# Ordering between the top-64 selection bias and the sparse-attention softmax on the vector engine

A Trainium2 kernel in raw Bass, reviewed for correctness before it was run.

## The reference

~~~python
import jax, jax.numpy as jnp
from jax import lax
import numpy as np
import math
D_MODEL = 1024
BATCH = 1
SEQ = 256
DEPTH = 4
CHUNK = 64
QBLOCK = 128
ROPE_THETA = 10000.0
EPS = 1e-6
N_MIXERS = 3
N_A = (DEPTH + 2) // 3
N_B = (DEPTH + 1) // 3
N_C = DEPTH // 3
A_WIDTH = D_MODEL
CONV_WIDTH = 3
B_HEADS = 16
B_HEAD_DIM = 64
B_WIDTH = B_HEADS * B_HEAD_DIM
IDX_HEADS = 8
IDX_DIM = 64
IDX_ROPE_DIM = 32
TOPK_MAX = 256
B_IN_COLS = 4 * B_WIDTH + IDX_HEADS * IDX_DIM + IDX_DIM + IDX_HEADS
C_HEADS = 16
C_Q_LORA = 384
C_KV_LORA = 256
C_NOPE = 64
C_ROPE = 32
C_V = 64
C_QK = C_NOPE + C_ROPE
C_WIDTH = C_HEADS * C_V
C_IN_COLS = C_Q_LORA + C_KV_LORA + C_ROPE + C_WIDTH
def rmsnorm(x, g):
    xf = x.astype(jnp.float32)
    y = xf * lax.rsqrt(jnp.mean(xf * xf, axis=-1, keepdims=True) + EPS)
    return (y * g.astype(jnp.float32)).astype(x.dtype)
def rope(x, pos):
    d = x.shape[-1]
    half = d // 2
    inv = ROPE_THETA ** (-jnp.arange(half, dtype=jnp.float32) / half)
    ang = pos.astype(jnp.float32)[..., None] * inv
    cos = jnp.cos(ang)[:, :, None, :]
    sin = jnp.sin(ang)[:, :, None, :]
    xf = x.astype(jnp.float32)
    x1, x2 = xf[..., :half], xf[..., half:]
    out = jnp.concatenate([x1 * cos - x2 * sin, x2 * cos + x1 * sin], axis=-1)
    return out.astype(x.dtype)
def chunk_visible(q_pos, k_pos):
    return (k_pos // CHUNK)[None, :] <= (q_pos // CHUNK)[:, None]
def short_conv_mixer(xn, w_in, conv_w, conv_b, w_out):
    bg, cg, hv, z = jnp.split(xn @ w_in, 4, axis=-1)
    u = cg * hv
    y = lax.conv_general_dilated(
        u, conv_w[:, None, :].astype(u.dtype), window_strides=(1,),
        padding=[(CONV_WIDTH - 1, 0)], dimension_numbers=("NWC", "WIO", "NWC"),
        feature_group_count=A_WIDTH) + conv_b
    return (bg * y * jax.nn.silu(z)) @ w_out
def dsa_mixer(xn, positions, w_in, q_norm, k_norm, w_out):
    bsz, seq, _ = xn.shape
    cuts = np.cumsum([B_WIDTH, B_WIDTH, B_WIDTH, B_WIDTH, IDX_HEADS * IDX_DIM, IDX_DIM]).tolist()
    q, k, v, z, qi, ki, wi = jnp.split(xn @ w_in, cuts, axis=-1)
    q = rope(rmsnorm(q.reshape(bsz, seq, B_HEADS, B_HEAD_DIM), q_norm), positions)
    k = rope(rmsnorm(k.reshape(bsz, seq, B_HEADS, B_HEAD_DIM), k_norm), positions)
    v = v.reshape(bsz, seq, B_HEADS, B_HEAD_DIM)
    qi = qi.reshape(bsz, seq, IDX_HEADS, IDX_DIM)
    qi = jnp.concatenate([rope(qi[..., :IDX_ROPE_DIM], positions), qi[..., IDX_ROPE_DIM:]], axis=-1)
    ki = ki[:, :, None, :]
    ki = jnp.concatenate([rope(ki[..., :IDX_ROPE_DIM], positions), ki[..., IDX_ROPE_DIM:]], axis=-1)[:, :, 0, :]
    wi = wi * (IDX_HEADS ** -0.5 * IDX_DIM ** -0.5)
    topk = min(TOPK_MAX, seq // 4)
    nb = seq // QBLOCK
    scale = B_HEAD_DIM ** -0.5
    def blocks(t):
        return t.reshape((bsz * nb, QBLOCK) + t.shape[2:])
    bidx = jnp.repeat(jnp.arange(bsz, dtype=jnp.int32), nb)
    qstart = jnp.tile(jnp.arange(nb, dtype=jnp.int32) * QBLOCK, bsz)
    k_pos = jnp.arange(seq, dtype=jnp.int32)
    def attend(args):
        q_b, qi_b, w_b, b, q0 = args
        k_b, v_b, ki_b = k[b], v[b], ki[b]
        rel = jax.nn.relu(jnp.einsum("qhd,sd->qhs", qi_b, ki_b).astype(jnp.float32))
        score = jnp.einsum("qh,qhs->qs", w_b.astype(jnp.float32), rel)
        q_pos = q0 + jnp.arange(QBLOCK, dtype=jnp.int32)
        score = jnp.where(chunk_visible(q_pos, k_pos), score, -jnp.inf)
        top_val, top_idx = lax.top_k(score, topk)
        valid = jnp.isfinite(top_val)
        k_sel = k_b[top_idx]
        v_sel = v_b[top_idx]
        logits = jnp.einsum("qhd,qkhd->qhk", q_b, k_sel).astype(jnp.float32) * scale
        logits = jnp.where(valid[:, None, :], logits, -jnp.inf)
        p = jax.nn.softmax(logits, axis=-1).astype(v_sel.dtype)
        return jnp.einsum("qhk,qkhd->qhd", p, v_sel)
    o = lax.map(attend, (blocks(q), blocks(qi), blocks(wi), bidx, qstart))
    o = o.reshape(bsz, seq, B_WIDTH)
    return (o * jax.nn.silu(z)) @ w_out
def dense_chunk_attention(q, k, v, scale):
    bsz, seq, heads, dqk = q.shape
    nb = seq // QBLOCK
    qb = q.reshape(bsz, nb, QBLOCK, heads, dqk).transpose(1, 0, 2, 3, 4)
    starts = jnp.arange(nb, dtype=jnp.int32) * QBLOCK
    k_pos = jnp.arange(seq, dtype=jnp.int32)
    def attend(args):
        q_b, q0 = args
        logits = jnp.einsum("bqhd,bshd->bhqs", q_b, k).astype(jnp.float32) * scale
        mask = chunk_visible(q0 + jnp.arange(QBLOCK, dtype=jnp.int32), k_pos)
        logits = jnp.where(mask[None, None], logits, -jnp.inf)
        p = jax.nn.softmax(logits, axis=-1).astype(v.dtype)
        return jnp.einsum("bhqs,bshd->bqhd", p, v)
    o = lax.map(attend, (qb, starts))
    return o.transpose(1, 0, 2, 3, 4).reshape(bsz, seq, heads, v.shape[-1])
def mla_mixer(xn, positions, w_in, q_lat_norm, kv_lat_norm, w_uq, w_ukv, q_norm, k_norm, w_out):
    bsz, seq, _ = xn.shape
    cuts = np.cumsum([C_Q_LORA, C_KV_LORA, C_ROPE]).tolist()
    cq, ckv, kr, z = jnp.split(xn @ w_in, cuts, axis=-1)
    q = (rmsnorm(cq, q_lat_norm) @ w_uq).reshape(bsz, seq, C_HEADS, C_QK)
    kv = (rmsnorm(ckv, kv_lat_norm) @ w_ukv).reshape(bsz, seq, C_HEADS, C_NOPE + C_V)
    k_nope, v = kv[..., :C_NOPE], kv[..., C_NOPE:]
    k = jnp.concatenate([k_nope, jnp.broadcast_to(kr[:, :, None, :], (bsz, seq, C_HEADS, C_ROPE))], axis=-1)
    q = rmsnorm(q, q_norm)
    k = rmsnorm(k, k_norm)
    q = jnp.concatenate([q[..., :C_NOPE], rope(q[..., C_NOPE:], positions)], axis=-1)
    k = jnp.concatenate([k[..., :C_NOPE], rope(k[..., C_NOPE:], positions)], axis=-1)
    o = dense_chunk_attention(q, k, v, C_QK ** -0.5).reshape(bsz, seq, C_WIDTH)
    return (o * jax.nn.silu(z)) @ w_out
def first_inputs(seed: int = 0) -> dict:
    key = jax.random.key(seed)
    ks = iter(jax.random.split(key, 32))
    f32 = jnp.float32
    def dense(shape, fan_in):
        return jax.random.normal(next(ks), shape, f32) * fan_in ** -0.5
    def gain(shape):
        return 1.0 + 0.02 * jax.random.normal(next(ks), shape, f32)
    x = jax.random.normal(next(ks), (BATCH, SEQ, D_MODEL), f32)
    offset = jax.random.randint(next(ks), (BATCH,), 0, 64, dtype=jnp.int32) * CHUNK
    positions = offset[:, None] + jnp.arange(SEQ, dtype=jnp.int32)[None, :]
    return {
        "x": x,
        "positions": positions,
        "a_norm": gain((N_A, D_MODEL)),
        "a_w_in": dense((N_A, D_MODEL, 4 * A_WIDTH), D_MODEL),
        "a_conv_w": dense((N_A, CONV_WIDTH, A_WIDTH), CONV_WIDTH),
        "a_conv_b": 0.02 * jax.random.normal(next(ks), (N_A, A_WIDTH), f32),
        "a_w_out": dense((N_A, A_WIDTH, D_MODEL), A_WIDTH),
        "b_norm": gain((N_B, D_MODEL)),
        "b_w_in": dense((N_B, D_MODEL, B_IN_COLS), D_MODEL),
        "b_q_norm": gain((N_B, B_HEAD_DIM)),
        "b_k_norm": gain((N_B, B_HEAD_DIM)),
        "b_w_out": dense((N_B, B_WIDTH, D_MODEL), B_WIDTH),
        "c_norm": gain((N_C, D_MODEL)),
        "c_w_in": dense((N_C, D_MODEL, C_IN_COLS), D_MODEL),
        "c_q_lat_norm": gain((N_C, C_Q_LORA)),
        "c_kv_lat_norm": gain((N_C, C_KV_LORA)),
        "c_w_uq": dense((N_C, C_Q_LORA, C_HEADS * C_QK), C_Q_LORA),
        "c_w_ukv": dense((N_C, C_KV_LORA, C_HEADS * (C_NOPE + C_V)), C_KV_LORA),
        "c_q_norm": gain((N_C, C_QK)),
        "c_k_norm": gain((N_C, C_QK)),
        "c_w_out": dense((N_C, C_WIDTH, D_MODEL), C_WIDTH),
    }
def first_block(x, positions, a_norm, a_w_in, a_conv_w, a_conv_b, a_w_out,
              b_norm, b_w_in, b_q_norm, b_k_norm, b_w_out,
              c_norm, c_w_in, c_q_lat_norm, c_kv_lat_norm, c_w_uq, c_w_ukv, c_q_norm, c_k_norm, c_w_out):
    for i in range(DEPTH):
        kind, j = i % N_MIXERS, i // N_MIXERS
        if kind == 0:
            y = short_conv_mixer(rmsnorm(x, a_norm[j]), a_w_in[j], a_conv_w[j], a_conv_b[j], a_w_out[j])
        elif kind == 1:
            y = dsa_mixer(rmsnorm(x, b_norm[j]), positions, b_w_in[j], b_q_norm[j], b_k_norm[j], b_w_out[j])
        else:
            y = mla_mixer(rmsnorm(x, c_norm[j]), positions, c_w_in[j], c_q_lat_norm[j], c_kv_lat_norm[j],
                          c_w_uq[j], c_w_ukv[j], c_q_norm[j], c_k_norm[j], c_w_out[j])
        x = x + y
    return x
DEPTH_2 = 2
N_MIXERS_2 = 2
EXPAND = 2
D_INNER = EXPAND * D_MODEL
POOL_WINDOWS = (2, 4, 8, 16)
N_POOL_GROUPS = len(POOL_WINDOWS)
POOL_GROUP_DIM = D_INNER // N_POOL_GROUPS
SB_HEADS = 16
SB_QK_DIM = 64
SB_V_DIM = D_INNER // SB_HEADS
SB_QK_WIDTH = SB_HEADS * SB_QK_DIM
Q_BLOCK = 128
RMS_EPS = 1e-6
N_POOL_LAYERS = (DEPTH_2 + 1) // 2
N_SB_LAYERS = DEPTH_2 // 2
def rms_norm(x, g):
    x32 = x.astype(jnp.float32)
    inv = lax.rsqrt(jnp.mean(x32 * x32, axis=-1, keepdims=True) + RMS_EPS)
    return (x32 * inv * g.astype(jnp.float32)).astype(x.dtype)
def causal_pool_minus_self(u, window):
    S = u.shape[1]
    u32 = u.astype(jnp.float32)
    c = jnp.cumsum(u32, axis=1)
    c_shift = jnp.pad(c, ((0, 0), (window, 0), (0, 0)))[:, :S]
    count = jnp.minimum(jnp.arange(S) + 1, window).astype(jnp.float32)
    mean = (c - c_shift) / count[None, :, None]
    return (mean - u32).astype(u.dtype)
def pooling_mixer(u, w_in, w_group, scale, w_out):
    B, S, _ = u.shape
    proj = u @ w_in
    xb, z = jnp.split(proj, 2, axis=-1)
    xg = xb.reshape(B, S, N_POOL_GROUPS, POOL_GROUP_DIM)
    pooled = jnp.stack(
        [causal_pool_minus_self(xg[:, :, gi], w) for gi, w in enumerate(POOL_WINDOWS)],
        axis=2)
    mixed = jnp.einsum('bsgi,gio->bsgo', pooled, w_group).reshape(B, S, D_INNER)
    y = mixed * scale * jax.nn.silu(z)
    return y @ w_out
def stick_breaking_attention(q, k, v):
    S = q.shape[2]
    scale = 1.0 / math.sqrt(q.shape[-1])
    n_blocks = S // Q_BLOCK
    outs = []
    for bi in range(n_blocks):
        q_lo = bi * Q_BLOCK
        k_len = q_lo + Q_BLOCK
        qb = q[:, :, q_lo:q_lo + Q_BLOCK].astype(jnp.float32)
        kb = k[:, :, :k_len].astype(jnp.float32)
        vb = v[:, :, :k_len].astype(jnp.float32)
        z = jnp.einsum('bhqd,bhkd->bhqk', qb, kb) * scale
        q_pos = q_lo + jnp.arange(Q_BLOCK)
        k_pos = jnp.arange(k_len)
        mask = k_pos[None, :] < q_pos[:, None]
        log_beta = jax.nn.log_sigmoid(z)
        log_om = jnp.where(mask, jax.nn.log_sigmoid(-z), 0.0)
        later = lax.cumsum(log_om, axis=3, reverse=True) - log_om
        a = jnp.where(mask, jnp.exp(log_beta + later), 0.0)
        outs.append(jnp.einsum('bhqk,bhkd->bhqd', a, vb))
    return jnp.concatenate(outs, axis=2).astype(v.dtype)
def stick_breaking_mixer(u, w_in, w_out):
    B, S, _ = u.shape
    proj = u @ w_in
    q, k, v, z = jnp.split(
        proj, [SB_QK_WIDTH, 2 * SB_QK_WIDTH, 2 * SB_QK_WIDTH + D_INNER], axis=-1)
    q = q.reshape(B, S, SB_HEADS, SB_QK_DIM).transpose(0, 2, 1, 3)
    k = k.reshape(B, S, SB_HEADS, SB_QK_DIM).transpose(0, 2, 1, 3)
    v = v.reshape(B, S, SB_HEADS, SB_V_DIM).transpose(0, 2, 1, 3)
    o = stick_breaking_attention(q, k, v)
    o = o.transpose(0, 2, 1, 3).reshape(B, S, D_INNER)
    y = o * jax.nn.silu(z)
    return y @ w_out
def second_inputs(seed: int = 0) -> dict:
    key = jax.random.key(seed)
    ks = jax.random.split(key, 10)
    f32 = jnp.float32
    x = jax.random.normal(ks[0], (BATCH, SEQ, D_MODEL), f32)
    norm_g = 1.0 + 0.02 * jax.random.normal(ks[1], (DEPTH_2, D_MODEL), f32)
    pool_w_in = jax.random.normal(ks[2], (N_POOL_LAYERS, D_MODEL, 2 * D_INNER), f32) * D_MODEL ** -0.5
    pool_w = jax.random.normal(ks[3], (N_POOL_LAYERS, N_POOL_GROUPS, POOL_GROUP_DIM, POOL_GROUP_DIM), f32) * POOL_GROUP_DIM ** -0.5
    pool_scale = 1.0 + 0.02 * jax.random.normal(ks[4], (N_POOL_LAYERS, D_INNER), f32)
    pool_w_out = jax.random.normal(ks[5], (N_POOL_LAYERS, D_INNER, D_MODEL), f32) * D_INNER ** -0.5
    sb_w_in = jax.random.normal(ks[6], (N_SB_LAYERS, D_MODEL, 2 * SB_QK_WIDTH + 2 * D_INNER), f32) * D_MODEL ** -0.5
    sb_w_out = jax.random.normal(ks[7], (N_SB_LAYERS, D_INNER, D_MODEL), f32) * D_INNER ** -0.5
    norm_f = 1.0 + 0.02 * jax.random.normal(ks[8], (D_MODEL,), f32)
    return {"x": x, "norm_g": norm_g, "pool_w_in": pool_w_in, "pool_w": pool_w,
            "pool_scale": pool_scale, "pool_w_out": pool_w_out, "sb_w_in": sb_w_in,
            "sb_w_out": sb_w_out, "norm_f": norm_f}
def second_block(x, norm_g, pool_w_in, pool_w, pool_scale, pool_w_out, sb_w_in, sb_w_out, norm_f):
    h = x
    for i in range(DEPTH_2):
        u = rms_norm(h, norm_g[i])
        j = i // N_MIXERS_2
        if i % N_MIXERS_2 == 0:
            h = h + pooling_mixer(u, pool_w_in[j], pool_w[j], pool_scale[j], pool_w_out[j])
        else:
            h = h + stick_breaking_mixer(u, sb_w_in[j], sb_w_out[j])
    return rms_norm(h, norm_f)
def setup_inputs(seed=0):
    out = dict(first_inputs(seed))
    for name, value in second_inputs(seed + 1).items():
        if name != "x":
            out[name + "_2"] = value
    return out
def reference(
    x, positions, a_norm, a_w_in, a_conv_w, a_conv_b, a_w_out, b_norm, b_w_in, b_q_norm,
    b_k_norm, b_w_out, c_norm, c_w_in, c_q_lat_norm, c_kv_lat_norm, c_w_uq, c_w_ukv, c_q_norm,
    c_k_norm, c_w_out, norm_g_2, pool_w_in_2, pool_w_2, pool_scale_2, pool_w_out_2, sb_w_in_2,
    sb_w_out_2, norm_f_2,
):
    x = first_block(
        x, positions, a_norm, a_w_in, a_conv_w, a_conv_b, a_w_out, b_norm, b_w_in, b_q_norm,
        b_k_norm, b_w_out, c_norm, c_w_in, c_q_lat_norm, c_kv_lat_norm, c_w_uq, c_w_ukv,
        c_q_norm, c_k_norm, c_w_out,
    )
    return second_block(
        x, norm_g_2, pool_w_in_2, pool_w_2, pool_scale_2, pool_w_out_2, sb_w_in_2, sb_w_out_2,
        norm_f_2,
    )
_drawn_inputs = setup_inputs
def setup_inputs(seed=0):
    import zlib
    import numpy as np
    out = dict(_drawn_inputs(seed))
    spreads = {}
    factors = {'b_norm': 2.781,
     'b_q_norm': 8.0,
     'b_k_norm': 8.0,
     'c_norm': 8.0,
     'c_q_lat_norm': 8.0,
     'c_kv_lat_norm': 8.0,
     'c_q_norm': 8.0,
     'c_k_norm': 8.0,
     'norm_g_2': 4.042,
     'pool_scale_2': 7.192,
     'norm_f_2': 2.712}
    for name, (base, spread) in spreads.items():
        noise = np.random.default_rng([zlib.crc32(name.encode()), seed]).standard_normal(out[name].shape)
        drawn = base * np.exp(spread * noise) if base else spread * noise
        out[name] = __import__('jax').numpy.asarray(drawn.astype(out[name].dtype))
    for name, factor in factors.items():
        out[name] = (out[name] * factor).astype(out[name].dtype)
    return out
~~~

## The kernel before

This version failed with a data race:

~~~text
RaceCondition: Single-core race (core 0)
READ(pick_108) without proper synchronization with prior op WRITE(pick_108) which is DVE instruction #237, but this READ is only synchronized with DVE instructions through #236.
Prior Instruction I-2293 : DVE TensorScalarPtr wait:S[dve_chain]>=80 out=[dt.float32@pick_108_set+128:[[384, 128], [1, 256]]] in=[dt.float32@score_80_set+128:[[384, 128], [1, 256]], -200000000000000000000000000000000000000, -1000000000000000000000000000000] op0=AluOpType.is_gt reverse0=False op1=AluOpType.mult reverse1=False apply_transpose=False is_tensor_scalar_addr=False is_scalar_tensor_tensor=False is_tensor_tensor_scan=False negate_second_output=False  update:S[picked]++1
Current Instruction I-2301 : DVE TENSOR_TENSOR_REDUCE_ADD_MIN out=[dt.float32@work_115_set+128:[[2304, 128], [1, 256]], dt.float32@stat_114_set+1:[[16, 128], [1, 1]]] in=[dt.float32@aux_set+128:[[2048, 128], [1, 256]], dt.float32@pick_108_set+128:[[384, 128], [1, 256]], 300000000000000000000000000000000000000, -1] isa_opcode=174 verify=True op_name=TENSOR_TENSOR_REDUCE_ADD_MIN rd1_en=True subdim=0 shape=CustomDveShape.TTSS imm2=0.0 row=1 perf_max=0 stateful=False 
~~~

Parts that the change does not touch are left out, as marked.

~~~python
from contextlib import ExitStack
import numpy as np
import concourse.bass as bass
from concourse import mybir
F32 = mybir.dt.float32
F32R = mybir.dt.float32r
I32 = mybir.dt.int32
ACT = mybir.ActivationFunctionType
ALU = mybir.AluOpType
ds = bass.ds
P = 128
D = 1024
T = 256
NK = D // P
NT = T // P
SLOT = 4096
EPS = 1e-6
NEG = -1.0e30
HIDDEN = -1.0e38
TAKEN = -3.0e38
TOPK = 64
HEADS = 16
W384 = 384
MAGIC = 12582912.0
TWO_PI = (6.28125, 0.0019350051879882812, float(np.float32(2 * np.pi - 6.28125 - 0.0019350051879882812)))
PI_SAFE = 3.1415925
A0, B0, C0, A1, P0, S0, END = 0, 10, 22, 32, 42, 58, 74
G_A, G_CW, G_CB, G_B, G_C, G_N2, G_NF = 0, 16, 64, 80, 88, 96, 112
G_QL, G_KVL, G_BQ, G_BK, G_CQ, G_CK, G_PS = 120, 123, 125, 126, 127, 128, 129
G_COLS = 145
C_ID, C_ONE, C_TRI, C_IROW, C_COLS = 0, 128, 256, 384, 432
# ... lines 32 to 59 left out
def build(nc, a, out):
    ctx = ExitStack()
    with ctx:
# ... lines 63 to 117 left out
        G = put("G", [P, G_COLS])
# ... lines 119 to 139 left out
        acc = ctx.enter_context(nc.psum_tensor("acc", [P, 4, 512], F32))
        aux = ctx.enter_context(nc.psum_tensor("aux", [P, 4, 512], F32))
        sems = {}
        def sem(name):
            if name not in sems:
                sems[name] = ctx.enter_context(nc.semaphore(name))
# ... lines 146 to 188 left out
        TOKEN_UNITS = (B0, B0 + 2, B0 + 3, B0 + 4, B0 + 5)
        TOKEN_TILES = (32, 0, 8, 4, 12)
# ... lines 191 to 198 left out
        ORDER = (2, 3, 1, 0)
        POOL_UNITS = [("x", 0), ("z", 0), ("x", 1), ("mix", 0), ("z", 1), ("x", 2), ("mix", 1), ("z", 2), ("x", 3),
# ... lines 201 to 214 left out
        SPARSE_SPLITS = {first + q: (u, q) for first, u in ((2, B0 + 9), (8, B0 + 10), (12, B0 + 11)) for q in range(4)}
        MLA_SPLITS = {first + q: (u, q) for first, u in ((0, C0 + 7), (4, C0 + 8), (11, C0 + 9)) for q in range(4)}
        FILLERS = (("v", 1), ("z", 1), ("z", 2), ("v", 2), ("z", 3), ("v", 3))
        FILL = [(f, 4 * half, 4) for f in range(6) for half in range(2)]
        FILLED = (2, 4, 6, 8, 10, 12)
# ... lines 220 to 314 left out
        def _(act):
            me = Chain(act, sem("act_chain"))
            A = nc.scalar.activation
# ... lines 318 to 691 left out
        def _(dve):
            me = Chain(dve, sem("dve_chain"))
            V = nc.vector
            TT, TS, STT = V.tensor_tensor, V.tensor_scalar, V.scalar_tensor_tensor
# ... lines 696 to 771 left out
                dve.wait_ge(sem("r_psum"), m + 1)
                me.link(V.tensor_copy(r[:, :], aux[:, 1, 0:T]))
                if square:
                    TT(r2[:, :], r[:, :], r[:, :], ALU.mult).then_inc(sem("r2_ready"), 1)
            def two(ap):
                return ap.rearrange("p (n t) -> p n t", n=2)
            rb = r[:, :].rearrange("p (n t) -> p n t", n=1).broadcast_to([P, 2, T])
            def take(u, t, name, scale=None, s=None, space=acc):
                dve.wait_ge(unit_done, u + 1)
                for c in range(2):
                    src, dst = two(space[:, 2 * (u % 2 if s is None else s) + c, :]), arena[:, t + 2 * c:t + 2 * c + 2, :]
                    if scale is None:
                        ins = TT(dst, src, rb, ALU.mult)
                    else:
                        ins = STT(dst, src, scale, rb, ALU.mult, ALU.mult)
                ins.then_inc(sem(name), 1)
            dve.wait_ge(sem("ga_psum"), 1)
            me.link(V.tensor_copy(G[:, 0:16], acc[:, 3, 0:16]))
            renorm(0, G_A)
            token_squares(0)
            for q in range(4):
                first_quarter(1, q)
            dve.wait_ge(sem("g_psum"), 1)
            V.tensor_copy(G[:, 16:G_COLS], aux[:, 2, 16:G_COLS]).then_inc(sem("g_ready"), 1)
            dve.wait_ge(sem("g_ready"), 1)
            factor(0, square=True)
            def conv_layer(u0, j2, k):
                cgS, u0t, zr, bgr, sz, c1, g, yA = (arena[:, n, :] for n in (10, 11, 12, 13, 14, 15, 16, 17))
                w0 = G_CW + 24 * j2
                def col(n, j):
                    return G[:, ds(j + n, 1)]
                def step(b, j, u):
                    dve.wait_ge(unit_done, u + 1)
                    TT(zr, acc_tile(b, 3), r[:, :], ALU.mult).then_inc(sem("zr_ready"), 1)
                    dve.wait_ge(sem("cg_ready"), j + (8 * k + 1))
                    TT(u0t, cgS, acc_tile(b, 2), ALU.mult).then_inc(sem("u0_ready"), 1)
                    TT(bgr, acc_tile(b, 0), r[:, :], ALU.mult).then_inc(sem("acc_free"), 1)
                    dve.wait_ge(hi_ready, u * 2 + 5)
                    third = isinstance(u, int) and u == A0
                    split_half(b, 0, SLOT // 2, third)
                    dve.wait_ge(sem("u_ready"), j + (8 * k + 1))
                    me.link(TS(c1, upad[:, 2:T + 2], col(w0 + 16, j), col(G_CB + 8 * j2, j), ALU.mult, ALU.add))
                    me.link(STT(c1, upad[:, 1:T + 1], col(w0 + 8, j), c1, ALU.mult, ALU.add))
                    me.link(STT(c1, upad[:, 0:T], col(w0, j), c1, ALU.mult, ALU.add))
                    dve.wait_ge(hi_ready, u * 2 + 6)
                    split_half(b, SLOT // 2, SLOT, third)
                    dve.wait_ge(sem("gate_ready"), j + (8 * k + 1))
                    TT(yA, c1, g, ALU.mult).then_inc(sem("y_ready"), 1)
                for b in range(2):
                    step(b, b, u0 + b)
                with dve.Fori(1, 4) as i:
                    me.enter(i, 1, 6)
                    for b in range(2):
                        step(b, i * 2 + b, i * 2 + (u0 + b))
                me.leave(3)
            conv_layer(A0, 0, 0)
            split(A0 + 10)
            renorm(1, G_B)
            split(B0 + 1)
            factor(1, spread=False, log=True)
            split_quarter(B0 + 2, 0)
            split_quarter(B0 + 2, 1)
            dve.wait_ge(sem("tab_ready"), 12)
            def token_turn(e):
                for j in (2 * e, 2 * e + 1):
                    t, n = j % 2, 16 if e == 0 else 32
                    dve.wait_ge(sem("tok_raw"), j + 1)
                    if j >= 2:
                        dve.wait_ge(sem("tok_done"), j - 1)
                    raw, turn = by_head(raw_slot(j)), by_head(turn_slot(j))
                    sin = idx_tab[:, 1, t, :] if e == 0 else qk_tab[:, 1 - e % 2, 1, t, :]
                    TT(turn[:, :, 0:n], raw[:, :, n:2 * n], over_heads(sin[:, 0:n]), ALU.mult)
                    TT(turn[:, :, n:2 * n], raw[:, :, 0:n], over_heads(sin[:, n:2 * n]), ALU.mult)\
                        .then_inc(sem("tok_turn"), 1)
            def token_sums(e):
                for j in (2 * e, 2 * e + 1):
                    c = HEADS * (j % 2) + 8 * (e // 3)
                    dve.wait_ge(sem("tok_square"), j - 1)
                    V.tensor_reduce(hf[:, 0, 1 - e % 2, c:c + 8], by_head(square_slot(j)), mybir.AxisListType.X, ALU.add)\
                        .then_inc(sem("square_used"), 1)
            def half_mean(g):
                dve.wait_ge(sem("square_used"), 4 * g + 4)
                TS(half_heads(0, g), half_heads(0, g), 1 / 64, EPS, ALU.mult, ALU.add).then_inc(sem("hmB_ready"), 1)
            def half_factor(g):
                dve.wait_ge(sem("hrB_ready"), g + 1)
                me.link(newton(half_heads(1, g), half_heads(0, g), half_heads(2, g)))
                q = fqB.rearrange("p (t g h) -> p t g h", t=NT, g=2)[:, :, g, :]
                nq = nf[:, :].rearrange("p (t g h) -> p t g h", t=NT, g=2)[:, :, g, :]
                me.link(TS(q, q, 64 ** -0.5, None, ALU.mult))
                TS(nq, q, -1.0, None, ALU.mult).then_inc(sem("hfB_ready"), 1)
            split(B0 + 2, (1,))
            token_turn(0)
            split(B0 + 3, (0,))
            spread_copy(1)
            dve.wait_ge(sem("ki_raw"), 2)
            me.link(TS(wi[:, :, :], wi[:, :, :], float(8 ** -0.5 * 64 ** -0.5), None, ALU.mult))
            TT(ki_b[:, :, 0:16], kis[:, :, 16:32], idx_tab[:, 1, :, 0:16], ALU.mult)
            me.link(TT(ki_b[:, :, 16:32], kis[:, :, 0:16], idx_tab[:, 1, :, 16:32], ALU.mult))
            me.link(TT(kis[:, :, 0:32], kis[:, :, 0:32], idx_tab[:, 0, :, :], ALU.mult))
            me.link(TT(kis[:, :, 0:32], kis[:, :, 0:32], ki_b[:, :, :], ALU.add))
            V.tensor_copy(kis[:, :, 64:P], kis[:, :, 0:64]).then_inc(sem("ki_done"), 1)
            split(B0 + 3, (1,))
            split(B0 + 4, (0,))
            token_turn(1)
            split(B0 + 4, (1,))
            token_sums(1)
            token_turn(2)
            for h in range(8):
                dve.wait_ge(sem("idx_relu"), h + 1)
                for t, (lo, hi) in enumerate(((0, P), (P, W384))):
                    w, src = wi[:, t, h:h + 1], relu[h % 2]
                    if h == 0:
                        ins = TS(score[:, lo:hi], src[:, lo:hi], w, None, ALU.mult)
                    else:
                        ins = STT(score[:, lo:hi], src[:, lo:hi], w, score[:, lo:hi], ALU.mult, ALU.add)
                    if t == 0:
                        ins.then_inc(sem("idx_half"), 1)
                    else:
                        ins.then_inc(sem("idx_used"), 1)
                dve.wait_ge(sem("idx_half"), h + 1)
                dve.wait_ge(sem("idx_used"), h + 1)
                if h == 2:
                    split(B0 + 5, (0,))
                if h == 4:
                    token_sums(2)
                    half_mean(0)
                if h == 6:
                    split(B0 + 5, (1,))
            half_factor(0)
            def top64(lo, hi):
                s = score[:, lo:hi]
                me.link(STT(s, mask[:, lo:hi], HIDDEN / NEG, s, ALU.mult, ALU.add))
                for _ in range(TOPK // 8):
                    me.link(V.max(top8[:, :], s))
                    me.link(V.match_replace(s, top8[:, :], s, TAKEN))
                TS(pick[:, lo:hi], s, (HIDDEN + TAKEN) / 2, NEG, ALU.is_gt, ALU.mult).then_inc(sem("picked"), 1)
            dve.wait_ge(sem("mask_in"), 16)
            top64(0, P)
            split(B0 + 6, (0,))
            token_turn(3)
            token_sums(3)
            split(B0 + 6, (1,))
            split(B0 + 7, (0,))
            token_turn(4)
            token_sums(4)
            half_mean(1)
            split(B0 + 7, (1,))
            half_factor(1)
            split(B0 + 8, (0,))
            top64(P, W384)
            split(B0 + 8, (1,))
            take(B0 + 7, 24, "z_raw")
            def gate(t, z0, o, n, gates):
                dve.wait_ge(sem("pv_done"), n)
                dve.wait_ge(sem("z_ready"), gates)
                dve.wait_ge(sem("yl_ready"), gate_n[0])
                TT(ytmp[:, :], o, arena[:, z0 + t, :], ALU.mult).then_inc(sem("y_ready"), 1)
                gate_n[0] += 1
            gate_n = [8]
            def softmax_heads(layer, bias, z0):
                h0 = HEADS * layer
                for i in range(HEADS + 4):
                    if layer == 0 and i == 10:
                        take(B0 + 9, 28, "z_raw")
                    if layer == 1 and i == 9:
                        take(C0 + 7, 44, "z_raw")
                    if i >= 5 and i % 2:
                        t = (i - 5) // 2
                        gate(t, z0, acc[:, 0, T * (t % 2):T * (t % 2) + T], h0 + 2 * t + 2, 2 * layer + 1 + t // 4)
                    if i < HEADS:
                        (L, st), S = logit_buf(i), aux[:, i % 2, :]
                        dve.wait_ge(sem("s_psum"), h0 + i + 1)
                        if i >= 4:
                            dve.wait_ge(sem("pt_psum"), h0 + i - 3)
                        for n, (lo, hi) in enumerate(((0, P), (P, W384))):
                            ins = V.tensor_tensor_reduce(L[:, lo:hi], S[:, lo:hi], bias[:, lo:hi], -1.0, 3.0e38,
                                                         ALU.add, ALU.min, st[:, n:n + 1])
                        me.link(ins)
                        by = fqB.rearrange("p (t h) -> p h t", t=NT)[:, i, :]
                        TT(st[:, 0:2], st[:, 0:2], by, ALU.mult).then_inc(sem("logits"), 1)
                    if 1 <= i <= HEADS:
                        h = i - 1
                        dve.wait_ge(sem("exp_ready"), 2 * (h0 + h) + 2)
                        L, st = logit_buf(h)
                        me.link(V.reciprocal(st[:, 2:4], st[:, 2:4]))
                        for n, (lo, hi) in enumerate(((0, P), (P, W384))):
                            ins = TS(L[:, lo:hi], L[:, lo:hi], st[:, 2 + n:3 + n], None, ALU.mult)
                        ins.then_inc(sem("p_ready"), 1)
                    if layer == 0 and i == 10:
                        dve.wait_ge(lo_ready, 2 * (B0 + 9) + 2)
                    if layer == 0 and 8 <= i - 2 < 14:
                        split_quarter(*SPARSE_SPLITS[i - 2])
                    if layer == 1 and i < 2:
                        turn_copy(13 + 2 * i)
                    if layer == 1 and i == 1:
                        q_factor(1)
                    if layer == 1 and i == 6:
                        dve.wait_ge(lo_ready, 2 * (C0 + 7) + 2)
                    if layer == 1 and i - 2 in MLA_SPLITS and 4 <= i - 2 < 13:
                        split_quarter(*MLA_SPLITS[i - 2])
            softmax_heads(0, pick, 24)
            dve.wait_ge(lo_ready, 2 * (B0 + 11) + 2)
            split(C0)
            renorm(2, G_C)
            split(C0 + 1)
            def turn_copy(i):
                dve.wait_ge(sem("head_turned"), i + 1)
                dst, gain = turn_out(i)
                TS(dst, heads96(turn_bank(i)), G[0:96, gain:gain + 1], None, ALU.mult).then_inc(sem("turn_out_v"), 1)
            def latent_low(n):
                gain = G_KVL + n - 3 if n >= 3 else G_QL + n
                STT(yl[:, n, :], aux_tile(n - 3) if n >= 3 else acc_tile(1, n), G[:, gain:gain + 1],
                    yh[:, n, :].bitcast(F32), ALU.mult, ALU.subtract).then_inc(sem("latl_ready"), 1)
            split(C0 + 2, (0,))
            factor(2, spread=False, log=True)
            dve.wait_ge(sem("rt_ready"), 3)
            me.link(TT(rr[:, :], rT[:, 4:6], rT[:, 4:6], ALU.mult))
            split(C0 + 2, (1,))
            dve.wait_ge(sem("lat_sq"), 8)
            me.link(STT(krc[:, :], lss[:, 2:4], 1 / 96, rr[:, :], ALU.mult, ALU.mult))
            me.link(TS(krc[:, :], krc[:, :], EPS, None, ALU.add))
            me.link(TT(lss[:, 4:6], lss[:, 4:6], lss[:, 6:8], ALU.add))
            me.link(STT(lms[:, 0:2], lss[:, 0:2], 1 / 256, rr[:, :], ALU.mult, ALU.mult))
            me.link(STT(lms[:, 2:4], lss[:, 4:6], 1 / 384, rr[:, :], ALU.mult, ALU.mult))
            TS(lms[:, :], lms[:, :], EPS, None, ALU.add).then_inc(sem("lat_ms"), 1)
            spread_copy(2)
            dve.wait_ge(sem("lat_root"), 1)
            me.link(newton(lfac[:, :], lms[:, :], lscr[:, :]))
            for n in (0, 2):
                ins = TT(lfac[:, n:n + 2], lfac[:, n:n + 2], rT[:, 4:6], ALU.mult)
            ins.then_inc(sem("lat_f"), 1)
            dve.wait_ge(sem("lat_f"), 1)
            TS(lat[:, 1, 384:640], acc[:, 1, 48:304], lfac[:, 1:2], None, ALU.mult)
            TS(krs[:, 1, :], acc[:, 1, 304:336], rT[:, 5:6], None, ALU.mult)
            TS(lat[:, 1, 336:384], acc[:, 1, 0:48], lfac[:, 3:4], None, ALU.mult)
            TS(lat[:, 1, 0:336], acc[:, 3, 0:336], lfac[:, 3:4], None, ALU.mult).then_inc(sem("lat_v"), 1)
            split(C0 + 3, (0,))
            dve.wait_ge(sem("lath_ready"), 2)
            latent_low(3)
            latent_low(4)
            split(C0 + 3, (1,))
            take(C0 + 2, 40, "z_raw", s=1, space=aux)
            dve.wait_ge(sem("lath_ready"), 5)
            for n in range(3):
                latent_low(n)
            split(C0 + 4)
            def k_factor(g):
                dve.wait_ge(sem("k_root"), g + 1)
                newton(c_heads(1, 1, g), c_heads(0, 1, g), c_heads(2, 1, g)).then_inc(sem("k_factor"), 1)
            def q_factor(g):
                dve.wait_ge(sem("q_root"), g + 1)
                q = c_heads(1, 0, g)
                me.link(newton(q, c_heads(0, 0, g), c_heads(2, 0, g)))
                me.link(TS(q, q, 96 ** -0.5, None, ALU.mult))
                TS(nf[:, :].rearrange("p (t g h) -> p t g h", t=NT, g=2)[:, :, g, :], q, -1.0, None, ALU.mult)\
                    .then_inc(sem("q_factor"), 1)
                dve.wait_ge(sem("q_factor"), g + 1)
            for c in range(4):
                name, count = kv_signal(2 * c + 1)
                dve.wait_ge(sem(name), count)
                src = c_bank(2 * c + 1).rearrange("p (h d) -> p h d", d=128)
                h = 4 * (c % 2)
                V.tensor_copy(kfull[2 * (c // 2) + 1][:, h:h + 4, 0:64], src[:, :, 0:64]).then_inc(sem("k_raw_v"), 1)
                V.tensor_copy(vC[:, 1, 256 * c:256 * c + 256].rearrange("p (h d) -> p h d", d=64), src[:, :, 64:128])\
                    .then_inc(sem("kv_out_v"), 1)
                if c == 3:
                    k_factor(0)
                for t in range(NT):
                    e = 2 * c + t
                    dve.wait_ge(sem("k_squared"), e + 1)
                    V.tensor_reduce(hf[:, 0, 1, HEADS * t + 4 * c:HEADS * t + 4 * c + 4],
                                    k_square(e).rearrange("p (h d) -> p h d", d=64), mybir.AxisListType.X, ALU.add)\
                        .then_inc(sem("k_summed"), 1)
                if c % 2:
                    g = c // 2
                    dve.wait_ge(sem("k_summed"), 4 * g + 4)
                    for t in range(NT):
                        ins = TS(c_heads(0, 1, g)[:, t, :], c_heads(0, 1, g)[:, t, :], 1 / 96, krc[:, t:t + 1],
                                 ALU.mult, ALU.add)
                    ins.then_inc(sem("k_ms"), 1)
            for c in range(4):
                name, count = q_signal(2 * c + 1)
                dve.wait_ge(sem(name), count)
                h, g = 4 * (c % 2), c // 2
                V.tensor_copy(qraw[2 * g + 1][:, h:h + 4, :],
                              c_bank(9 + 2 * c)[:, 0:W384].rearrange("p (h d) -> p h d", d=96))\
                    .then_inc(sem("q_out_v"), 1)
                if c == 0:
                    k_factor(1)
                for t in range(NT):
                    dve.wait_ge(sem("q_squared"), 2 * c + t + 1)
                    V.tensor_reduce(hf[:, 0, 0, HEADS * t + 4 * c:HEADS * t + 4 * c + 4],
                                    work[:, 4 + t, :].rearrange("p (h d) -> p h d", d=96), mybir.AxisListType.X, ALU.add)\
                        .then_inc(sem("q_summed"), 1)
                if c % 2:
                    dve.wait_ge(sem("q_summed"), 4 * g + 4)
                    TS(c_heads(0, 0, g), c_heads(0, 0, g), 1 / 96, EPS, ALU.mult, ALU.add).then_inc(sem("q_ms"), 1)
                if c < 2:
                    split(C0 + 5 + c)
                if c == 2:
                    turn_copy(1)
                    turn_copy(3)
            for i in range(5, 13, 2):
                turn_copy(i)
            q_factor(0)
            softmax_heads(1, mask, 40)
            dve.wait_ge(lo_ready, 2 * (C0 + 9) + 2)
            split(A1)
            renorm(3, G_A + 8)
            split(A1 + 1)
            factor(3, square=True)
            conv_layer(A1, 1, 1)
            gate_n[0] = 32
            split(A1 + 10)
            renorm(4, G_N2)
            split(P0 + 1)
            factor(4)
            mid = slice(16, 16 + T)
            def pool_y_low(g):
                dve.wait_ge(sem("yh_ready"), 32 + g + 1)
                rows = slice(4 * (g % 2), 4 * (g % 2) + 4)
                hi, lo = (yh, yl) if g < 2 else (y2h, y2l)
                TT(lo[:, rows, :], arena[:, 39:43, :], hi[:, rows, :].bitcast(F32), ALU.subtract)\
                    .then_inc(sem("yl_ready"), 1)
            for i, (kind, g) in enumerate(POOL_UNITS):
                dve.wait_ge(unit_done, P0 + i + 1)
                psum = [two(acc[:, 2 * (i % 2) + c, :]) for c in range(2)]
                if kind == "x":
                    if g:
                        dve.wait_ge(sem("pooled"), g)
                    for c in range(2):
                        ins = TT(pad[0][:, 2 * c:2 * c + 2, mid], psum[c], rb, ALU.mult)
                        ins.then_inc(sem("xb_taken"), 1)
                    split(P0 + i + 2)
                elif kind == "z":
                    split(P0 + i + 2)
                    if g:
                        pool_y_low(g - 1)
                        dve.wait_ge(sem("yl_ready"), 32 + g)
                    for c in range(2):
                        ins = TT(arena[:, 39 + 2 * c:41 + 2 * c, :], psum[c], rb, ALU.mult)
                    ins.then_inc(sem("z_raw"), 1)
                else:
                    dve.wait_ge(sem("z_ready"), 4 + g + 1)
                    for n in range(4):
                        c = G_PS + 4 * ORDER[g] + n
                        ins = STT(arena[:, 39 + n, :], acc_tile(i % 2, n), G[:, c:c + 1], arena[:, 39 + n, :],
                                  ALU.mult, ALU.mult)
                    ins.then_inc(sem("y_ready"), 1)
                    gate_n[0] += 1
                    split(P0 + i + 2)
            pool_y_low(3)
            split(P0 + 14)
            split(P0 + 15)
            split(S0)
            renorm(5, G_N2 + 8)
            split(S0 + 1)
            factor(5)
            take(S0, 0, "sb_raw", 0.125)
            split(S0 + 2)
            take(S0 + 1, 8, "sb_raw")
            split(S0 + 3)
            take(S0 + 2, 4, "sb_raw", 0.125)
            split(S0 + 4)
            take(S0 + 3, 12, "sb_raw")
            split(S0 + 5)
            take(S0 + 4, 32, "z_raw")
            split(S0 + 6)
            dve.wait_ge(sem("stick_in"), 16)
            for i in range(HEADS + 3):
                if 1 <= i <= HEADS:
                    h = i - 1
                    dve.wait_ge(sem("ln_ready"), h + 1)
                    l = work[:, 2 + h % 2, :]
                    STT(l, work[:, h % 2, :], 0.0, l, ALU.max, ALU.add).then_inc(sem("sp_ready"), 1)
                if i < HEADS:
                    dve.wait_ge(sem("z_psum"), i + 1)
                    if i >= 2:
                        dve.wait_ge(sem("a_ready"), i - 1)
                    TT(work[:, i % 2, :], aux[:, i % 2, 0:W384], mask[:, :], ALU.add).then_inc(sem("zs_ready"), 1)
                if i in FILLED:
                    kind, n = FILLERS[FILLED.index(i)]
                    if kind == "z":
                        take(S0 + 6 + FILLED.index(i), 32 + 4 * n, "z_raw", s=1)
                if 1 <= i < 15:
                    split_quarter(S0 + 7 + (i - 1) // 2, (i - 1) % 2 * 2)
                if 1 <= i <= HEADS:
                    h = i - 1
                    dve.wait_ge(sem("c_psum"), h + 1)
                    TT(work[:, h % 2, :], work[:, h % 2, :], aux[:, 2 + h % 2, 0:W384], ALU.subtract)\
                        .then_inc(sem("expo_ready"), 1)
                if i >= 3:
                    h = i - 3
                    dve.wait_ge(sem("sb_pv"), h + 1)
                    dve.wait_ge(sem("z_ready"), 9 + h // 4)
                    dve.wait_ge(sem("yl_ready"), gate_n[0])
                    TT(ytmp[:, :], acc[:, h % 2, 0:T], arena[:, 32 + h, :], ALU.mult).then_inc(sem("y_ready"), 1)
                    gate_n[0] += 1
                if 1 <= i < 15:
                    split_quarter(S0 + 7 + (i - 1) // 2, (i - 1) % 2 * 2 + 1)
            split(S0 + 14)
# ... lines 1173 to 1181 left out
        def _(pool):
            TT, TS = nc.gpsimd.tensor_tensor, nc.gpsimd.tensor_scalar
# ... lines 1184 to 1366 left out
        def _(pe):
# ... lines 1368 to 1376 left out
            def unit(u, tiles, h, l, before=None, k0=0, first=True, part=None):
                K, C = unit_shape(u)
# ... lines 1379 to 1816 left out
_INS = ["x", "positions", "a_norm", "a_w_in", "a_conv_w", "a_conv_b", "a_w_out", "b_norm", "b_w_in", "b_q_norm",
# ... lines 1818 to 1820 left out
_FLAT = ["a_norm", "a_conv_w", "a_conv_b", "b_norm", "c_norm", "c_q_lat_norm", "c_kv_lat_norm", "norm_g_2",
         "pool_scale_2", "norm_f_2"]
def kernel(**inputs):
# ... lines 1824 to 1831 left out
    a = {name: nc.dram_tensor("in_" + name, v.shape, mybir.dt.from_np(v.dtype), kind="ExternalInput").ap()
         for name, v in arrays.items()}
    out = nc.dram_tensor("out", (1, T, D), F32, kind="ExternalOutput").ap()
# ... lines 1835 to 1838 left out
~~~

## The change

The sparse layer builds an additive bias `pick` in two column ranges, one per query tile, with `top64(0, P)` and `top64(P, W384)`. The softmax of that layer adds the bias to the raw scores in a fused add-and-min instruction on the same engine. The change has the vector engine wait until both selections have signalled `picked` before it enters `softmax_heads(0, pick, 24)`, so that the bias has landed before any head reads it.

~~~diff
--- before.py
+++ after.py
@@ -968,8 +968,9 @@
                     if layer == 1 and i == 6:
                         dve.wait_ge(lo_ready, 2 * (C0 + 7) + 2)
                     if layer == 1 and i - 2 in MLA_SPLITS and 4 <= i - 2 < 13:
                         split_quarter(*MLA_SPLITS[i - 2])
+            dve.wait_ge(sem("picked"), 2)
             softmax_heads(0, pick, 24)
             dve.wait_ge(lo_ready, 2 * (B0 + 11) + 2)
             split(C0)
             renorm(2, G_C)
~~~

## The check

The check is the build for the chip, then a run in the instruction-level simulator with its race detector on. The run must end, and the outputs must be finite and agree with the reference within bounds. The ways it can end:

A. it passes
B. a data race: two accesses to the same memory (SBUF, PSUM or DRAM) that nothing orders, a PSUM bank conflict among them
C. a semaphore race: a wait that different increments can meet, or an increment or clear that is not ordered with a wait and can change what the wait sees
D. deadlock or hang: instructions wait on each other for ever, whether the build finds the cycle, the simulator stops, or the run times out
E. NaN or inf turns up in an output or on the way
F. wrong values: finite, but they differ from the reference by more than the check allows
G. a read of memory that was never written or still holds another tile's data, or an access out of bounds
H. the build refuses the kernel: no space, an operand or instruction that the hardware rules do not allow, or a check of the builder such as low-precision accumulation
I. the chip stops the program with an error

## The review, before the run

**The reported race.** The writer is the last line of `top64`: `TS(pick[:, lo:hi], ...).then_inc(sem("picked"), 1)`. It is the only instruction there without `me.link`. The reader is `V.tensor_tensor_reduce(L[:, lo:hi], S[:, lo:hi], bias[:, lo:hi], ...)` on the same queue. The Trainium skill's Vector engine page says that program order and the pipeline drain do not make a same-engine read-after-write safe, so a semaphore is needed. The report names instruction #237, with the read covered through #236. That is the write of `pick[:, 128:384]` from the second call.

**Counts.** `top64` is called twice, and each call adds 1 to `picked`. In the code shown nothing else raises or clears it. A wait for 2 can therefore be met only after both writes complete. Neither call is in a `Fori`, so the value is 2 once and stays there. Both increments precede the wait in the vector queue and depend on nothing after it, so the wait cannot block itself. `g_ready` and `lat_f` already use this pattern.

**Placement.** The wait sits at the indentation of `softmax_heads(0, pick, 24)`, outside the function, so it runs once before head 0. All 16 heads read `pick` afterwards and nothing rewrites it. Layer 1 passes `mask`, which is covered by `dve.wait_ge(sem("mask_in"), 16)`.

**Next accesses in the head loop.**
- The two reduces write disjoint `L` ranges and disjoint `st` columns. `me.link(ins)` on the second also covers the first, because the detector tracks vector completion as "through #N".
- `by` reads `fqB`. In `half_factor` the scaling of `q` is linked, and both groups are finished before the second `top64`. In layer 1, `q_factor(0)` and `q_factor(1)` end in a wait and precede heads 0 and 8.
- The trace shows `work` with 2304 columns (six rows of 384) and `stat` with 16. Together with the `i >= 4` wait, this suggests four logit buffers with four statistics each. Reuse at head `i` waits for `pt_psum >= h0 + i - 3`, the tensor engine's read of head `i - 4`. The statistics of head `i - 4` are covered by `exp_ready >= 2 * (h0 + h) + 2`, consumed three trips earlier.
- The reciprocal is linked before the two `TS` instructions that use it as a scalar, and `p_ready` rides on the second.
- Layer 1 starts without a `pt_psum` wait for heads 0 to 3. The layer 0 gates waited for `pv_done` up to 16, which should put the layer 0 uses of those rows behind it.

**PSUM.** Scores use `aux` banks 0 and 1, and the gates read `acc` bank 0. `take(B0 + 9, ...)` has u = 19, which is odd, so it reads `acc` banks 2 and 3. The change adds no PSUM access. The tensor-engine side that frees the score banks is not shown.

**Numerics.** The reduce appears to give `L = -(S + bias)` and the minimum of it, that is, minus the row maximum. Multiplying by `fqB` and using `nf = -q` as the scale gives exp(fq·(S + bias − max)), which is consistent. Kept entries have s = -3e38, below the -2e38 threshold, so their bias is zero. Hidden and unselected entries get -1e30. Queries 0 to 63 see exactly 64 keys, so eight rounds of eight take only visible ones. The values stay finite in fp32.

**Uninitialised reads and build.** The two ranges 0:128 and 128:384 cover `pick` fully. The simulator already reached the fused instruction, and one more wait on an existing semaphore brings no new operand or allocation.

**Least trust.** The failing run stopped at the first head of the sparse softmax. The rest of this loop, its interleaved `split_quarter` calls and their `lo_ready` waits, and everything later were not exercised by that run. The scalar and tensor engine programs are hidden. A second ordering gap there is the main remaining risk, followed by a value error in the fused reduce. Nothing in the visible code shows either.

Chances: A 0.74, B 0.10, C 0.02, D 0.04, E 0.02, F 0.05, G 0.01, H 0.01, I 0.01.

Forecast: A

## The result

The version passed the check. It also gave the right result on a Trainium2 chip.

## Why

**The selection bias.** `top64` ends with `TS(pick[:, lo:hi], ...).then_inc(sem("picked"), 1)`. Every other vector instruction in that function goes through `me.link`, so this one is outside the chain. The earlier run reports the write of 256 columns at offset 128, `pick[:, 128:384]`, as instruction #237.

The read has output `stat` column 1, `aux` offset 128 and a width of 256. In code order that is the second range (`n = 1`) of trip `i = 0` of `softmax_heads(0, pick, 24)`, the first place that reads `pick` as `bias`. It was covered only through #236.

The read of `pick[:, 0:128]` comes just before it and was not reported. Its writer, `top64(0, P)`, precedes the linked instructions of the second call, and the printed write itself waits with `wait:S[dve_chain]>=80`. One write was therefore uncovered.

**What orders it now.** `dve.wait_ge(sem("picked"), 2)` stands after both `top64` calls and before trip 0. The code shown has two increments, each a plain call outside any `Fori`, and no clear. The value 2 therefore means that both writes have completed. The two runs differ only by this line: the first failed on that pair and the second passed.

**Slips that would have broken it (none was run).**
- A wait for 1 could be met by the first call's increment alone, which leaves the reported write uncovered.
- A wait for 3 would never be met by the two increments shown.
- The wait for 2 placed ahead of `top64(P, W384)` would hold the vector queue before the instruction that supplies the second increment.

**Layer 1.** `softmax_heads(1, mask, 40)` never reads `pick`. Its bias is `mask`, guarded by `dve.wait_ge(sem("mask_in"), 16)` before the first `top64`.

**Reads that follow inside a head.** `me.link(ins)` stands between the reduces and the multiply of `st[:, 0:2]`. That multiply's other operand, `fqB`, is scaled by a linked instruction in `half_factor`, and `half_factor(1)` comes before the second `top64`. The reciprocal of `st[:, 2:4]` is linked ahead of the two multiplies that take it as a scalar. Without either link the fault would be of the same kind: a vector result read later on the same queue with no wait between. No race was reported here.

**Reuse of the logit rows.** From head 4 on, `dve.wait_ge(sem("pt_psum"), h0 + i - 3)` waits on the signal that counts head `i - 4`. A target one lower would not by itself take in the most recent use of the row if there are four buffers, which the 16 columns of `stat` and the four used per head suggest.

**Numbers.** The printed write carries the threshold -2e38 and the factor -1e30. Taken entries hold -3e38 and get a zero bias. Hidden entries, near -1e38, and unselected visible ones get -1e30. If `TAKEN` lay above the threshold, the selected keys would be masked as well. The run agreed with the reference.

**Not settled.** The tensor and scalar programs are left out, so what frees the score banks and what consumes `L` is known only through the pass. No run shows whether the missing wait ever changed a value.

## On a chip

The chip run gave the right result, but neither that nor the simulator pass shows that the earlier version would have misread `pick`. The code puts other vector instructions, such as the two in `take(B0 + 7, 24, "z_raw")`, between the write and the read, and the Trainium skill's "VectorE: DVE Perf Modes" page measured that one intervening vector instruction removes the stale read in its cases. So on a chip this gap could have stayed hidden; the earlier version on a chip was not run.

## The review in hindsight

The forecast was right. The deciding step was the count: "`top64` is called twice, and each call adds 1 to `picked`", joined to the placement of the wait after both calls and before head 0. It also asked whether the wait could block its own queue, and closed that by order in the code.

The second useful step was to go past the reported pair to the next accesses in the loop: the linked reduce, the linked reciprocal, `fqB`, and the reuse of the logit rows. A fix for one reported race says nothing of the next one, and the pass bears out those closures.

"The failing run stopped at the first head of the sparse softmax" was right but was stated without being counted out. The `stat` column 1, the `aux` offset 128 and the width 256 in the trace fit trip 0, which is the first to read `pick`. The review also did not say why the first range of `pick` escaped the report, namely that later linked instructions already covered it.

## What to carry to other kernels

When an instruction signals a semaphore of its own in place of the engine's chain link, look for a wait on that semaphore before every reader, readers on the same engine included. The Trainium skill's Vector engine page says that program order there does not make a read-after-write safe. Count the increments over all calls, and check that the wait's number takes in the last write the reader depends on and that no other increments can reach it first; a report on one range may mean that the other was covered by chance through later linked work. Then follow the next accesses in the same loop, because a run that stopped at the first race has not tested them.
